# A change to a kernel

A Trainium2 kernel in raw Bass. Each change is traced through the code before it is run; then its result is given, and at the end why.

## The inputs

From the reference program:

~~~python
D_MODEL = 1024
BATCH = 1
SEQ = 512
DEPTH = 1
MIX_WIDTH = D_MODEL
HEAD_DIM = 64
ATT_WIDTH = MIX_WIDTH // 2
ATT_HEADS = ATT_WIDTH // HEAD_DIM
IDX_HEADS = 4
IDX_DIM = HEAD_DIM
TOPK_MAX = 256
Q_BLOCK = 128
ROPE_THETA = 10000.0
INDEXER_SCALE = (IDX_HEADS ** -0.5) * (IDX_DIM ** -0.5)
SSD_WIDTH = MIX_WIDTH - ATT_WIDTH
SSD_HEAD_DIM = 64
SSD_HEADS = SSD_WIDTH // SSD_HEAD_DIM
SSD_GROUPS = 2
D_STATE = 64
CONV_WIDTH = 4
CONV_CH = SSD_WIDTH + 2 * SSD_GROUPS * D_STATE
CHUNK = 128
N_GROUPS_MOE = 4
EXPERTS_PER_GROUP = 4
N_EXPERTS = N_GROUPS_MOE * EXPERTS_PER_GROUP
TOP_K_IN_GROUP = 2
EXPERT_FF = 256
ALPHA = (2 * DEPTH) ** 0.25
BETA = (8 * DEPTH) ** -0.25
LN_EPS = 1e-5
IN_SPLIT_SIZES = (ATT_WIDTH, HEAD_DIM, HEAD_DIM, IDX_HEADS * IDX_DIM, IDX_DIM, IDX_HEADS, SSD_WIDTH, CONV_CH, SSD_HEADS)
IN_WIDTH = sum(IN_SPLIT_SIZES)
IN_SPLIT_POINTS = tuple(int(v) for v in np.cumsum(IN_SPLIT_SIZES)[:-1])
BLOCK = 128
EPS = 1e-6
MLA_HEADS = 8
MLA_NOPE = 64
def setup_inputs(seed=0):
    out = dict(first_inputs(seed))
    for name, value in second_inputs(seed + 1).items():
        if name != "x":
            out[name + "_2"] = value
    return out
def setup_inputs(seed=0):
    import zlib
    import numpy as np
    out = dict(_drawn_inputs(seed))
    spreads = {}
    factors = {'conv_b': 2.947,
     'b_route_group': 4.511,
     'b_route_expert': 4.594,
     'norm_attn_2': 4.921,
     'b_gate_2': 14.94,
     'norm_ckv_2': 3.734,
     'q_norm_mla_2': 5.187,
     'k_norm_mla_2': 4.442,
     'q_norm_dil_2': 4.383,
     'k_norm_dil_2': 5.154,
     'b_router_group_2': 19.601,
     'b_router_expert_2': 30.57,
     'norm_ffn_2': 6.447}
    for name, (base, spread) in spreads.items():
        noise = np.random.default_rng([zlib.crc32(name.encode()), seed]).standard_normal(out[name].shape)
        drawn = base * np.exp(spread * noise) if base else spread * noise
        out[name] = jnp.asarray(drawn.astype(out[name].dtype))
    for name, factor in factors.items():
        out[name] = (out[name] * factor).astype(out[name].dtype)
    return out
~~~

## The kernel

This version passes the check below. Parts that the changes do not touch are left out, as marked.

~~~python
from contextlib import ExitStack, nullcontext
import numpy as np
import concourse.bass as bass
from concourse import mybir
F32 = mybir.dt.float32
BF16 = mybir.dt.bfloat16
F32R = mybir.dt.float32r
I32 = mybir.dt.int32
U32 = mybir.dt.uint32
ALU = mybir.AluOpType
ACT = mybir.ActivationFunctionType
AX = mybir.AxisListType.X
P = 128
SEQ = 512
TT = SEQ // P
DM = 1024
KD = DM // P
# ... lines 18 to 34 left out
S1, S2 = 96, 64
W_SLOTS = 4
SLOTS_2 = 7
def most_tiles(experts, slots):
    return experts + 2 * SEQ // slots
SLOTS1, SLOTS2 = S1 * most_tiles(E1, S1), S2 * most_tiles(E2, S2)
VECS = [("dt_bias", 8), ("a_log", 8), ("d_skip", 8), ("ssd_norm_w", 512), ("ln1_g", DM), ("ln1_b", DM),
        ("b1", G1 + E1), ("ln2_g", DM), ("ln2_b", DM), ("norm_attn", DM), ("norm_ckv", 256),
        ("q_norm_mla", 96), ("k_norm_mla", 96), ("q_norm_dil", 192), ("k_norm_dil", 192),
        ("b_gate", 2 * DM), ("norm_ffn", DM), ("b2", G2 + E2)]
# ... lines 45 to 67 left out
def constants():
# ... lines 69 to 89 left out
    c["half_row"] = 2 * (k[:, None] % S2) + k[:, None] // S2
# ... lines 91 to 111 left out
class Core:
    def __init__(self, nc, ctx, d):
        self.nc, self.ctx, self.d = nc, ctx, d
        self.uid = 0
        self.held = ExitStack()
# ... lines 117 to 120 left out
        self.gather_sems = [ctx.enter_context(nc.semaphore(f"gathered{i}")) for i in range(4 + 2 * TT)]
    def sem(self, name):
        self.uid += 1
        sem = self.held.enter_context(self.nc.semaphore(f"{name}_{self.uid}"))
        self.held_sems.append(sem)
        return sem
    def lasting_sem(self, name):
        return self.ctx.enter_context(self.nc.semaphore(name))
    def retire(self):
        old = self.held, self.held_sems
        self.held, self.held_sems = ExitStack(), []
        return old
    def sb(self, ctx, name, shape, dt=F32, side="left"):
        return ctx.enter_context(self.nc.sbuf_tensor(name, shape, dt, side=side))
    def ps(self, ctx, name, shape=(P, 512), dt=F32):
        return ctx.enter_context(self.nc.psum_tensor(name, list(shape), dt))
    def turned_rows(self, ctx, name):
        self.rows_held = ctx.enter_context(ExitStack())
# ... lines 139 to 171 left out
def transpose_split(k, name, src, dst, blocks):
    nc = k.nc
    with ExitStack() as s:
# ... lines 175 to 199 left out
def transpose_tiles(k, name, src, dst, blocks):
    nc = k.nc
    with ExitStack() as s:
# ... lines 203 to 233 left out
def place_block1(k, ctx):
    k.consts = k.sb(k.ctx, "consts", [P, NCONST])
    k.consts_b = k.sb(k.ctx, "consts_b", [P, NCONST_B], BF16)
    with ExitStack() as over:
        k.w1_over_x = k.sb(over, f"e2_w1_{SLOTS_2 - 1}", [P, KD * 2 * FF])
    k.x1 = k.sb(k.ctx, "x_res", [P, TT, DM])
    k.row_stats = k.sb(k.ctx, "row_stats", [P, TT, 2, 6])
    k.logits = k.sb(k.ctx, "logits", [P, TT, G2 + E2])
    with ExitStack() as over:
        k.w1_over_rows = [k.sb(over, f"e2_w1_{i}", [P, KD * 2 * FF]) for i in (2, 3)]
# ... lines 244 to 253 left out
def front(k, ctx):
# ... lines 255 to 277 left out
    with ExitStack() as s:
# ... lines 279 to 292 left out
        x_in = [k.sem(f"x_in{i}") for i in range(4)]
# ... lines 294 to 309 left out
        with nc.Block() as block:
            @block.sync
            def _(sp):
                sp.dma_start(w_t[:, 0], d["w_in_t"][FIRST[0]]).then_inc(wt_in[0], 16)
                for c in range(4):
                    sp.dma_start(xT[:, 2 * c:2 * c + 2], d["xT"][:, 2 * c:2 * c + 2]).then_inc(x_in[c], 16)
# ... lines 316 to 458 left out
            def _(act):
# ... lines 460 to 485 left out
                for c in range(KD):
                    act.wait_ge(x_in[c // 2], 16)
# ... lines 488 to 638 left out
def attention(k, name, units, out, lanes=2, stats=None, sync=None, aside=None, retired=None, shared=False, fill=0):
# ... lines 640 to 656 left out
    with ExitStack() as s:
# ... lines 658 to 686 left out
        with nc.Block() as block:
# ... lines 688 to 692 left out
            def _(pool):
# ... lines 694 to 696 left out
                if retired is not None:
                    for sem in retired[1]:
# ... lines 699 to 816 left out
    if retired is not None:
        retired[0].close()
def state_space(k, ctx):
# ... lines 820 to 824 left out
    with ExitStack() as s2:
# ... lines 826 to 956 left out
                    pool.tensor_tensor(At[:, u % 2], bc(k.c("after"), 1, 4), bc(A[:, c, 4 * g:4 * g + 4], 2, P),
                                       ALU.mult).then_inc(at_ready, 1)
# ... lines 959 to 1103 left out
                            dve.wait_ge(ydiag_done, u - 1)
                        dve.tensor_tensor(MT[:, u % 2], L[:, u % 2], bc(Gm[:, c % 2, u % 2, :], 1, 4),
                                          ALU.mult).then_inc(mt_ready, 1)
                    if c < TT - 1:
                        inputs(c + 1)
                        masked(c + 1)
                    else:
                        dve.wait_ge(squared, TT - 1)
                        mean_squares(0, TT - 1)
                    dve.wait_ge(ydiag_done, 2 * (c + 1))
                    dve.tensor_tensor(y2[:], y1[:], b_y[:], ALU.add).then_inc(y_free, 1)
                    dve.wait_ge(y_free, c + 1)
                    dve.tensor_tensor(k.y[:, c, :], y2[:], k.sz[:, c, :], ALU.mult).then_inc(y_ready, 1)
                dve.wait_ge(rms_ready, 1)
                step(dve.reciprocal(ms[:, 3, 0:TT - 1], ms[:, 2, 0:TT - 1]))
                normalise(0)
                normalise(1)
                dve.wait_ge(squared, TT)
                mean_squares(TT - 1, TT)
                normalise(2)
                dve.wait_ge(rms_ready, 2)
                step(dve.reciprocal(ms[:, 3, TT - 1:TT], ms[:, 2, TT - 1:TT]))
                normalise(3)
def row_stats(dve, stats, x, half):
    return dve.bn_stats(stats[:, half, :], x[:, half * 512:(half + 1) * 512])
def out_rows(k, name, src, xT, tmp, vecs, loads, router, lg, rows, finished, scale=None, gain_cols=None, early=None, over_rows=None, spill=None):
    nc, x1 = k.nc, k.x1
    centred = gain_cols is None
    W = lg.shape[-1]
    q0, READY = k.chunks_loaded - 2, 4
    gain, shift = vecs
    with ExitStack() as s:
        more = [k.sb(s, f"{name}_more_{x}", [P, 4, 512], F32R) for x in ("hi", "lo")]
        wr, bv = k.sb(s, f"{name}_wr", [P, KD, W]), k.sb(s, f"{name}_bv", [P, W])
        mv = k.sb(s, f"{name}_mv", [P, TT, 2])
        m = k.sb(s, f"{name}_m", [P, 4, TT])
        obank = [k.ps(s, f"{name}_o{i}") for i in range(5)]
        tb = [k.ps(s, f"{name}_t{i}") for i in range(2)]
        lbank = k.ps(s, f"{name}_l")
        (vec_in, wr_in, wr_ready, hi_ready, lo_ready, piece_done, done0, done1, t_done, split_hi, split_lo, taken0, row_ready,
         normed, summed, ms_ready, root, x_turned, xT_a, xT_b, logits, step_d) = (
            k.sem(f"{name}_{n}") for n in ("vec_in", "wr_in", "wr_ready", "hi", "lo", "piece", "done0", "done1", "t_done",
                                           "split_hi", "split_lo", "taken0", "row_ready", "normed", "summed", "ms", "root",
                                           "x_turned", "xT_a", "xT_b", "logits", "step"))
        def piece(part, j):
            return k.w_ring[part][:, j % 8] if j % 8 < 4 else more[part][:, j % 8 - 4]
        def second_bank(tt):
            return obank[4] if tt == 0 else obank[tt - 1]
        def logits_bank(tt):
            return obank[4][:, 0:W] if tt == TT - 1 else lbank[:, tt * W:(tt + 1) * W]
        with nc.Block() as block:
            @block.sync
            def _(sp):
                sp.dma_start(wr[:], router[0]).then_inc(wr_in, 16)
# ... lines 1158 to 1168 stand in the diff
                        over_rows(sp)
                    sp.wait_ge(normed, tt + 1)
                    sp.dma_start(rows[tt * P:(tt + 1) * P, :], finished(tt)).then_inc(k.rows_stored, 16)
                    if spill:
                        sp.dma_start(spill[0][:, tt, :], x1[:, tt, :]).then_inc(spill[1], 16)
            @block.tensor
            def _(pe):
                def turn(b):
                    if b >= 2:
                        pe.wait_ge(split_lo, b - 1)
                    for tt in range(TT):
                        ins = pe.transpose(tb[b % 2][:, tt * P:(tt + 1) * P], src(tt, b), k.c("ident"))
                    ins.then_inc(t_done, 1)
                def turn_row(tt):
                    if centred:
                        pe.wait_ge(normed, tt + 1)
                    else:
                        pe.wait_ge(row_ready, tt + 1)
                    if tt:
                        pe.wait_ge(xT_a, tt)
                        pe.wait_ge(xT_b, tt)
                    for b in range(KD):
                        ins = pe.transpose(tb[b // 4][:, b % 4 * P:(b % 4 + 1) * P], x1[:, tt, b * P:(b + 1) * P],
                                           k.c("ident"))
                    ins.then_inc(x_turned, 1)
                def score(tt):
                    if tt == 0:
                        pe.wait_ge(wr_ready, 1)
                    pe.wait_ge(xT_a, tt + 1)
                    pe.wait_ge(xT_b, tt + 1)
                    for c in range(KD):
                        ins = pe.matmul(logits_bank(tt), xT[:, c, tt * P:(tt + 1) * P], wr[:, c, :],
                                        start=(c == 0), stop=(c == KD - 1))
                    ins.then_inc(logits, 1)
                def passes(out, j, tt):
                    c = j % KD
                    return three_passes(pe, out, (k.xh[:, c, tt * P:(tt + 1) * P], k.xl[:, c, tt * P:(tt + 1) * P]),
                                        (piece(0, j), piece(1, j)), c == 0, c == KD - 1)
                turn(0)
                turn(1)
                for c in range(KD):
                    if c + 2 < KD:
                        turn(c + 2)
                    pe.wait_ge(split_lo, c + 1)
                    if c >= READY:
                        pe.wait_ge(lo_ready, c + 1 - READY)
                    for tt in range(TT):
                        ins = passes(obank[tt][:], c, tt)
                        if c == KD - 1:
                            ins.then_inc(done0, 1)
                        elif tt == TT - 1:
                            ins.then_inc(piece_done, 1)
                for tt in range(TT):
                    if tt:
# ... lines 1223 to 1288 left out
            def _(dve):
# ... lines 1290 to 1307 left out
                def logits_of(tt):
                    dve.wait_ge(logits, max(TT - 1, tt + 1))
                    bank = logits_bank(tt)
                    if centred:
                        step(dve.tensor_tensor(lg[:, tt, :], bank, bv[:], ALU.add))
                    else:
                        step(dve.scalar_tensor_tensor(lg[:, tt, :], bank, m[:, 3, tt:tt + 1], bv[:], ALU.mult, ALU.add))
# ... lines 1315 to 1327 left out
                dve.wait_ge(vec_in, 16 * len(loads))
                for tt in range(TT):
# ... lines 1330 to 1339 left out
                    else:
# ... lines 1341 to 1343 left out
                        dve.tensor_scalar(m[:, 1, tt:tt + 1], m[:, 0, tt:tt + 1], 1.0 / DM, EPS, ALU.mult,
# ... lines 1345 to 1356 left out
def head_rms(k, ctx, name, count, head, then=None):
# ... lines 1358 to 1377 left out
def project(k, name, lhsT, chunks, evac, ahead=0, then=(), after=None, turn=None, aside=None, aside_act=None, load=None, ready=0, prefill=False,
# ... lines 1379 to 1388 left out
    with ExitStack() as s:
# ... lines 1390 to 1394 left out
        afters, first, middle, last = after or (0, None, None, None)
# ... lines 1396 to 1474 left out
                                               (wh[:, j % RING, 0:width[i]], wl[:, j % RING, 0:width[i]]),
                                               c == 0, c == kd - 1)
                            if c < kd - 1 and tt == TT - 1:
                                ins.then_inc(piece_done, 1)
                            elif c == kd - 1 and tt < TT - 1:
                                ins.then_inc(done, 1)
                        if c == kd - 1:
                            ins.then_inc(piece_done, 1)
                        for b in turned_after(j):
                            pe.wait_ge(finished, i)
                            if b >= 2:
                                pe.wait_ge(turn_free, b - 1)
                            for tt in range(TT):
                                a = turn_src(b // 4, tt, b % 4)
                                ins = pe.transpose(tbanks[b % 2][0:a.shape[1], tt * P:(tt + 1) * P], a, k.c("ident"))
                            ins.then_inc(turned, 1)
            @block.vector
            def _(dve):
                step = Chain(dve, step_d)
                def low_turned(first, end):
                    for b in range(first, end):
                        hi, lo = turn_dst(b // 4, b % 4), turn_low(b // 4, b % 4)
                        dve.wait_ge(turn_out, b + 1)
                        dve.tensor_tensor(lo, tbanks[b % 2][:], hi.bitcast(F32), ALU.subtract).then_inc(turn_rest, 1)
                if aside:
                    aside(dve, step)
                for i in range(n):
                    for tt in range(TT):
                        if turn_low and 1 <= i <= turns and tt % 2 == 0:
                            low_turned(4 * (i - 1) + tt, 4 * (i - 1) + tt + 2)
                        if tt < TT - 1:
                            dve.wait_ge(done, i * (TT - 1) + tt + 1)
                        else:
                            dve.wait_ge(piece_done, kd * (i + 1))
                        evac(dve, step, i, tt, banks[(i * TT + tt) % NBANK]).then_inc(free, 1)
                        dve.wait_ge(free, i * TT + tt + 1)
                    if turn_low:
                        dve.sem_inc(finished, 1)
                    if i < afters:
                        if first:
                            first(dve, step, i).then_inc(first_done, 1)
                        else:
                            dve.sem_inc(first_done, 1)
                        if last:
                            dve.wait_ge(middle_done, i + 1)
                            last(dve, step, i)
                            dve.sem_inc(finished, 1)
def expert_weights(k, name, ctx):
    w1 = [k.sb(ctx, f"{name}_w1_{i}", [P, KD * 2 * FF]) for i in range(W_SLOTS)]
    w2 = [k.sb(ctx, f"{name}_w2_{i}", [P, 2 * DM]) for i in range(W_SLOTS)]
    w1_in, w2_in = ([k.sem(f"{name}_{n}{i}") for i in range(W_SLOTS)] for n in ("w1", "w2"))
    return w1, w2, w1_in, w2_in
def first_loads(sp, weights, slots, w_gu, w_dn):
    w1, w2, w1_in, w2_in = weights
# ... lines 1529 to 1535 stand in the diff
    k.gate = k.sb(ctx, f"{name}_gate", [P, 2, TT])
    k.slot = k.sb(ctx, f"{name}_slot", [P, 2, TT], U32)
# ... lines 1538 to 1544 stand in the diff
            k.sb(s, f"{name}_{n}", [P, TT]) for n in ("gmax", "gsum", "gp", "max1", "max2", "gap", "gapexp", "psum",
                                                      "share", "keymax"))
        g_diff, g_exp, g_key, g_hot = (k.sb(s, f"{name}_g{i}", [P, TT, G]) for i in range(4))
        mine, key, hot1, rest, hot2 = (k.sb(s, f"{name}_e{i}", [P, TT, PG]) for i in range(5))
        wide = k.sb(s, f"{name}_wide", [P, TT, G, PG])
        OH = k.sb(s, f"{name}_oh", [P, 2, TT, G, PG])
        picked = k.sb(s, f"{name}_picked", [P, 2, TT, E])
        M, ones, before = (k.sb(s, f"{name}_{n}", shape, BF16) for n, shape in (("m", [P, TT, E]), ("ones", [P, P]),
                                                                              ("before", [P, P])))
        full = k.sb(s, f"{name}_full", [P, J])
        above = k.sb(s, f"{name}_above", [P, E, J])
        past = k.sb(s, f"{name}_past", [P, 2, TT, J])
        extra, cum, base, zero = (k.sb(s, f"{name}_{n}", [P, E]) for n in ("extra", "cum", "base", "zero"))
        cmp = k.sb(s, f"{name}_cmp", [1, NT - E, E])
        tef = k.sb(s, f"{name}_tef", [1, NT - E])
        pos, q, over, tile, own, r, slotf = (k.sb(s, f"{name}_{n}", [P, 2, TT]) for n in ("pos", "q", "over", "tile",
                                                                                         "own", "r", "slotf"))
        ohr = k.sb(s, f"{name}_ohr", [P, 2, TT, S])
        ohj = k.sb(s, f"{name}_ohj", [P, 2, TT, NT])
        empty = k.sb(s, f"{name}_empty", [P, NT])
        rbank, totals, tbank = (k.ps(s, f"{name}_{n}") for n in ("rbank", "totals", "tbank"))
        (step_d, diff_ready, exp_ready, m_ready, rank_done, oh_ready, tok_done, bits_ready, xg_ready, tok_ready) = (
            k.sem(f"{name}_{n}") for n in ("step", "diff", "exp", "mready", "rank", "oh", "tok", "bits", "xg", "tokready"))
        with nc.Block() as block:
            @block.sync
            def _(sp):
                sp.wait_ge(k.rows_stored, 16 * TT)
                loads(sp)
            @block.gpsimd
# ... lines 1574 to 1579 stand in the diff
                pool.wait_ge(xg_ready, 2)
                pool.wait_ge(tok_ready, 1)
                for b in range(2):
                    pool.indirect_dma_start(k.xg[b][:], None, rows, bass.IndirectOffsetOnAxis(
                        ap=k.tok_of[:, b:b + 1], axis=0), bounds_check=SEQ - 1, oob_is_err=False).then_inc(x_in[b], 16)
            @block.tensor
            def _(pe):
                pe.wait_ge(bits_ready, 3)
                pe.wait_ge(m_ready, 1)
                flat = M[:].rearrange("p t e -> p (t e)")
                for tt in range(TT):
                    pe.matmul(totals[:, 0:E], ones[:], M[:, tt, :], start=(tt == 0), stop=(tt == TT - 1))
                pe.matmul(rbank[:, 0:TT * E], before[:], flat, start=True, stop=False)
                for tt in range(1, TT):
                    ins = pe.matmul(rbank[:, tt * E:TT * E], ones[:], flat[:, 0:(TT - tt) * E], start=False, stop=(tt == TT - 1))
                ins.then_inc(rank_done, 1)
                for j in range(2 * TT):
                    i, tt = divmod(j, TT)
                    if tt == 0:
                        pe.wait_ge(oh_ready, i + 1)
                    for g in range(1 if k.y_of is None else 2):
                        ins = pe.matmul(tbank[g * S:(g + 1) * S, 0:NT], ohr[:, i, tt, :], ohj[:, i, tt, :], start=(j == 0),
                                        stop=(j == 2 * TT - 1))
                ins.then_inc(tok_done, 1)
            @block.scalar
            def _(act):
                act.activation(ones[:], k.c("ones"), ACT.Copy).then_inc(bits_ready, 1)
                act.activation(before[:], k.c("before"), ACT.Copy).then_inc(bits_ready, 1)
                act.activation(full[:], k.c("iota")[:, 1:J + 1], ACT.Copy, scale=float(S)).then_inc(bits_ready, 1)
                act.wait_ge(diff_ready, 1)
                act.activation(g_exp[:], g_diff[:], ACT.Exp).then_inc(exp_ready, 1)
                act.wait_ge(diff_ready, 2)
                act.activation(gap_exp[:], gap[:], ACT.Exp).then_inc(exp_ready, 1)
            @block.vector
            def _(dve):
                step = Chain(dve, step_d)
                def first_best(x, best, down, key, onehot, n):
                    step(dve.reduce_max(best[:], x, AX))
                    step(dve.tensor_tensor(key, x, bc(best[:], 2, n), ALU.is_equal))
                    step(dve.tensor_tensor(key, key, down, ALU.mult))
                    step(dve.reduce_max(key_max[:], key, AX))
                    step(dve.tensor_tensor(onehot, key, bc(key_max[:], 2, n), ALU.is_equal))
                def down(n):
                    return bc(k.c("down")[:, P - n:P], 1, TT)
                def choose(i, hot):
                    step(dve.tensor_tensor(OH[:, i], bc(g_hot[:], 3, PG), bc(hot[:], 2, G), ALU.mult))
                step(dve.memset(zero[:], 0.0))
                gl = lg[:, :, 0:G]
                first_best(gl, group_max, down(G), g_key[:], g_hot[:], G)
                dve.tensor_tensor(g_diff[:], gl, bc(group_max[:], 2, G), ALU.subtract).then_inc(diff_ready, 1)
                step(dve.tensor_tensor(wide[:], lg[:, :, G:W].rearrange("p t (g e) -> p t g e", g=G),
                                       bc(g_hot[:], 3, PG), ALU.mult))
                step(dve.reduce_sum(mine[:], wide[:].rearrange("p t g e -> p t e g"), AX))
                first_best(mine[:], first_max, down(PG), key[:], hot1[:], PG)
                step(dve.scalar_tensor_tensor(rest[:], hot1[:], NEG, mine[:], ALU.mult, ALU.add))
# ... lines 1635 to 1656 left out
                step(dve.tensor_scalar(over[:], q[:], 1.0, None, ALU.min))
                step(dve.tensor_tensor(tile[:], tile[:], own[:], ALU.subtract))
                step(dve.tensor_tensor(tile[:], tile[:], over[:], ALU.mult))
# ... lines 1660 to 1688 left out
    retired[0].close()
# ... lines 1690 to 1694 left out
def experts(k, name, E, S, x_in, rows, w_gu, w_dn, out_rows, weights, late, tail):
    nc = k.nc
    NT, R = most_tiles(E, S), W_SLOTS
    w1, w2, w1_in, w2_in = weights
    with ExitStack() as s:
        xg = k.xg
# ... lines 1701 to 1705 left out
        y = [k.sb(s, f"{name}_y{i}", [S, DM]) for i in range(2)]
# ... lines 1707 to 1741 left out
        with nc.Block() as block:
            @block.sync
            def _(sp):
                used = sp.value_load(k.used[0:1, 0:1], min_val=E, max_val=NT)
                def load(e, i, b):
                    t = R * i + b
                    sp.wait_ge(gu_done, t - (R - 1))
                    sp.dma_start(w1[b][:], w_gu[bass.ds(e, 1)].rearrange("a p n -> (a p) n")).then_inc(w1_in[b], 16)
                    sp.wait_ge(w2_lo, t - (R - 1))
                    sp.dma_start(w2[b][:], w_dn[bass.ds(e, 1)].rearrange("a p n -> (a p) n")).then_inc(w2_in[b], 16)
# ... lines 1752 to 1755 left out
                sp.wait_ge(x_in[0], 16)
                first_loads(sp, weights, late, w_gu, w_dn)
# ... lines 1758 to 1765 left out
            def _(pool):
                used = pool.value_load(k.used[0:1, 0:1], min_val=E, max_val=NT)
                def tile(i, b, more):
                    t = R * i + b
                    if not isinstance(t, int) or t >= 2:
# ... lines 1771 to 1774 left out
                        pool.indirect_dma_start(xg[b % 2][:], None, rows, bass.IndirectOffsetOnAxis(
                            ap=idx[b % 2][:], axis=0), bounds_check=SEQ - 1, oob_is_err=False).then_inc(x_in[b % 2], 16)
# ... lines 1777 to 1782 left out
            def _(pe):
                used = pe.value_load(k.used[0:1, 0:1], min_val=E, max_val=NT)
                def turn_x(t, b, n):
                    pe.wait_ge(x_in[b % 2], 16 * n + 16)
# ... lines 1787 to 1789 left out
                    for c in range(KD):
                        ins = pe.transpose(xbank[c * 2 // KD][:, c * S % XH:c * S % XH + S],
                                           xg[b % 2][:, c * P:(c + 1) * P], k.c("ident")[0:S, 0:S])
# ... lines 1793 to 1811 left out
                def tile(i, b, more):
                    t = R * i + b
                    pe.wait_ge(w1_in[b], 16 * i + 16)
# ... lines 1815 to 1831 left out
            def _(dve):
# ... lines 1833 to 1845 left out
                def tile(i, b, more):
# ... lines 1847 to 1851 left out
                    dve.tensor_tensor(w2_part(k.xl, b, 0), w2[b][:].rearrange("p (q n) -> p q n", q=4),
# ... lines 1853 to 1870 left out
            def _(act):
# ... lines 1872 to 1886 left out
                def tile(i, b, more):
# ... lines 1888 to 1894 left out
                    act.wait_ge(w2_in[b], 16 * i + 16)
                    if not isinstance(t, int) or t >= 2:
                        act.wait_ge(y_done, t - 1)
                    act.activation(w2_part(k.xh, b, 0), w2[b][:].rearrange("p (q n) -> p q n", q=4),
# ... lines 1899 to 1910 left out
        self.of = [t % slots if t < E else (t - E) % spares for t in range(NT)]
        self.turn = [self.of[:t].count(self.of[t]) for t in range(NT)]
        self.last = [max([u for u in range(t) if self.of[u] == self.of[t]], default=None) for t in range(NT)]
def experts_moving(k, name, E, S, x_in, rows, w_gu, w_dn, out_rows, weights, late, tail):
    nc = k.nc
    w1, w2, w1_in, w2_in = weights
# ... lines 1917 to 1921 left out
    YG = DM // GROUPS
    with ExitStack() as s:
        xg = k.xg
# ... lines 1925 to 1948 left out
        with nc.Block() as block:
            @block.sync
            def _(sp):
                used = sp.value_load(k.used[0:1, 0:1], min_val=E, max_val=NT)
                def load(e, t):
                    b, u = slot.of[t], slot.last[t]
                    sp.wait_ge(gu_done, u + 1)
                    sp.dma_start(w1[b][:], w_gu[bass.ds(e, 1)].rearrange("a p n -> (a p) n")).then_inc(w1_in[b], 16)
                    sp.wait_ge(y_done, u + 1)
                    sp.dma_start(w2[b][:], w_dn[bass.ds(e, 1)].rearrange("a p n -> (a p) n")).then_inc(w2_in[b], 16)
                sp.wait_ge(x_in[0], 16)
# ... lines 1960 to 1969 left out
            def _(pool):
# ... lines 1971 to 1978 left out
                def tile(t, more):
                    if t >= 2:
                        pool.wait_ge(x_turned, t - 1)
                        pool.indirect_dma_start(xg[t % 2][:], None, rows, bass.IndirectOffsetOnAxis(
                            ap=k.tok_of[:, t:t + 1], axis=0), bounds_check=SEQ - 1, oob_is_err=False).then_inc(
                                x_in[t % 2], 16)
# ... lines 1985 to 1999 left out
            def _(pe):
                used = pe.value_load(k.used[0:1, 0:1], min_val=E, max_val=NT)
                def turn_x(t):
                    pe.wait_ge(x_in[t % 2], 16 * (t // 2) + 16)
# ... lines 2004 to 2006 left out
                    for c in range(KD):
                        ins = pe.transpose(xbank[c * 2 // KD][:, c * S % XH:c * S % XH + S],
                                           xg[t % 2][:, c * P:(c + 1) * P], k.c("ident")[0:S, 0:S])
# ... lines 2010 to 2025 left out
                def down(t):
                    b = slot.of[t]
                    pe.wait_ge(w2_in[b], 16 * slot.turn[t] + 16)
# ... lines 2029 to 2031 left out
                    for m in range(2):
                        for c in range(2):
                            ins = pe.matmul(ybank[t % 2][m * S:(m + 1) * S, :], hT[:, c * S:(c + 1) * S],
                                            w2[b][:, c * DM + m * 512:c * DM + (m + 1) * 512], start=(c == 0), stop=(c == 1))
                    ins.then_inc(y_done, 1)
                def tile(t, more):
                    pe.wait_ge(w1_in[slot.of[t]], 16 * slot.turn[t] + 16)
# ... lines 2039 to 2107 left out
class CombineOut:
    def __init__(self, k, name, out_rows, room, back, spilled, free_from, out):
        self.k, self.out_rows, self.back, self.spilled, self.free_from, self.out = k, out_rows, back, spilled, free_from, out
        self.rows = [room[j // 4][:, j % 4 * DM:(j % 4 + 1) * DM] for j in range(2 * TT)]
        self.x = back[:].rearrange("p (t n) -> p t n", t=TT)
        self.row_in, self.row_base = k.gather_sems[4:], list(k.gathered[4:])
# ... lines 2114 to 2141 left out
class Combine:
    def __init__(self, k, name, out_rows, room, x, out):
        self.k, self.out_rows, self.x, self.out = k, out_rows, x, out
        self.rows = [room[j // 4][:, j % 4 * DM:(j % 4 + 1) * DM] for j in range(2 * TT)]
        self.row_in, self.row_base = k.gather_sems[4:], list(k.gathered[4:])
# ... lines 2147 to 2170 left out
class CombineAndNorm:
    def __init__(self, k, name, out_rows, room, scale, vecs, then):
        self.k, self.out_rows, self.scale, self.then = k, out_rows, scale, then
        self.rows = [room[j // 4][:, j % 4 * DM:(j % 4 + 1) * DM] for j in range(2 * TT)]
        self.row_in, self.row_base = k.gather_sems[4:], list(k.gathered[4:])
# ... lines 2176 to 2249 left out
    def add(self, dve, banks):
        k, m = self.k, self.m
        step, x = Chain(dve, self.step_d), k.x1
        def mean_square(tt):
            dve.wait_ge(self.squared, tt + 1)
            dve.tensor_scalar(m[:, 4, tt:tt + 1], m[:, 3, tt:tt + 1], 1.0 / DM, EPS, ALU.mult, ALU.add).then_inc(
# ... lines 2256 to 2306 left out
def angles(k, dve, step, pi32, pos, work, cos, sin):
# ... lines 2308 to 2311 left out
    ang, turns, over = work
# ... lines 2313 to 2319 left out
    step(dve.tensor_scalar(over[:], cos[:], float(np.pi), -2 * float(np.pi), ALU.is_gt, ALU.mult))
    step(dve.tensor_tensor(cos[:], cos[:], over[:], ALU.add))
    step(dve.tensor_scalar(cos[:], cos[:], EDGE, -EDGE, ALU.min, ALU.max))
    return dve.tensor_scalar(sin[:], sin[:], EDGE, -EDGE, ALU.min, ALU.max)
def latent_projections(k, v, qT, kT):
# ... lines 2325 to 2332 left out
    with ExitStack() as s:
# ... lines 2334 to 2646 left out
def latent_attention(k):
    nc, d = k.nc, k.d
    with ExitStack() as s:
# ... lines 2650 to 2660 left out
        retired = k.retire()
        attention(k, "mlaatt", units, lambda g: k.o_mla[:, order[g], :].rearrange("p (h d) -> p h d", h=8), lanes=1,
                  retired=retired, fill=4)
# ... lines 2664 to 2669 left out
def dilated_attention(k, ctx):
    nc, d = k.nc, k.d
    NG, NU = len(DIL), TT * 8
    with ExitStack() as s:
        with ExitStack() as over:
            k.oT_over_raw = [k.sb(over, f"oT_{x}", [P, 4, SEQ], F32R, side="right") for x in ("dil_hi", "mla_lo", "dil_lo")]
# ... lines 2676 to 2690 left out
        for turn, g in enumerate(DIL_ORDER):
            fold = DIL[g][1] > 1
            with ExitStack() as s1:
# ... lines 2694 to 2723 left out
                    sp.wait_ge(folded_out, 2 * TT * 16)
                    for f in (1, 2):
                        sp.dma_start(o_raw[:, f], d["folded"][f - 1].rearrange("(t p) n -> p t n", p=P)).then_inc(
                            folded_in, 16)
                retired = None if turn == 1 else k.retire()
                attention(k, f"dilatt{g}", units, lambda t: o_raw[:, g, t, 0:512].rearrange("p (h d) -> p h d", h=8),
                          stats=[lambda j, count=1, a=a: o_raw[:, g, j // 8, a + j % 8:a + j % 8 + 2 * count - 1:2]
                                 for a in (512, 520)],
                          sync=store if fold else load_back, retired=retired, fill=4)
def merged_branches(k, ctx):
    nc = k.nc
    NG = len(DIL)
    o_raw = k.o_raw
    nmax, den = (o_raw[:, :, :, a:a + 8] for a in (512, 520))
    diff, e, part = (k.sb(ctx, f"merge_{n}", [P, NG, TT, 8]) for n in ("diff", "e", "part"))
    least, total, inv = (k.sb(ctx, f"merge_{n}", [P, TT, 8]) for n in ("least", "total", "inv"))
    tmp = k.sb(ctx, "merge_tmp", [P, 512])
    diff_ready, e_ready = k.sem("merge_diff"), k.sem("merge_e")
    def weights(act):
        act.wait_ge(diff_ready, 1)
        act.activation(e[:], diff[:], ACT.Exp).then_inc(e_ready, 1)
    def merge(dve, step):
        dve.wait_ge(k.folded_in, 2 * 16)
        step(dve.tensor_tensor(least[:], nmax[:, 0], nmax[:, 1], ALU.min))
        step(dve.tensor_tensor(least[:], least[:], nmax[:, 2], ALU.min))
        for g in range(NG):
            ins = dve.tensor_tensor(diff[:, g], least[:], nmax[:, g], ALU.subtract)
            if g < NG - 1:
                step(ins)
        ins.then_inc(diff_ready, 1)
        dve.wait_ge(e_ready, 1)
        for g in range(NG):
            step(dve.tensor_tensor(part[:, g], e[:, g], den[:, g], ALU.mult))
        step(dve.reduce_sum(total[:], part[:].rearrange("p g t h -> p t h g"), AX))
        step(dve.reciprocal(inv[:], total[:]))
        for g in range(NG):
            step(dve.tensor_tensor(e[:, g], e[:, g], inv[:], ALU.mult))
        for tt in range(TT):
            o = k.o_dil[:, tt, :].rearrange("p (h d) -> p h d", h=8)
            t3 = tmp[:].rearrange("p (h d) -> p h d", h=8)
            for g in range(NG):
                w = bc(e[:, g, tt, :], 2, HD)
                x = o_raw[:, g, tt, 0:512].rearrange("p (h d) -> p h d", h=8)
                step(dve.tensor_tensor(t3 if g else o, x, w, ALU.mult))
                if g:
                    step(dve.tensor_tensor(o, o, t3, ALU.add))
    return merge, weights
def second_block(k):
    nc, d = k.nc, k.d
    stage, last = ExitStack(), k.ctx.enter_context(ExitStack())
    k.sb(stage, "block2_w_room", [P, 2, KD, 512])
    k.sb(stage, "block2_ring_room", [P, 2, 4, 512])
    with ExitStack() as s:
        branches, folds = ExitStack(), ExitStack()
# ... lines 2778 to 2783 stand in the diff
        oT_lo = k.oT_over_raw[1:]
        last_gate = k.lasting_sem("last_gate")
        with ExitStack() as s1:
            bg = k.sb(s1, "gate_bias", [P, 2 * DM])
            bg_in = k.sem("gate_bias_in")
            def load_bias(sp):
                sp.dma_start(bg[:], k.vec("b_gate")).then_inc(bg_in, 16)
            def half(i):
                return gates[:, i // 2, :, i % 2 * 512:(i % 2 + 1) * 512]
            def add_bias(dve, step, i, tt, bank):
                if (i, tt) == (0, 0):
                    dve.wait_ge(bg_in, 16)
                return dve.tensor_tensor(half(i)[:, tt], bank[:], bg[:, i * 512:(i + 1) * 512], ALU.add)
            def sigmoid(act, i):
                return act.activation(half(i), half(i), ACT.Sigmoid)
            merge, weights = merged_branches(k, s1)
            project(k, "gates", k.xs_lhs, columns(d["w_gates"], 512), add_bias, ahead=2,
                    then=columns(d["w_o_mla"], 512), after=(3, None, sigmoid, None), aside=merge, aside_act=weights, load=load_bias,
                    turn=(2, lambda i, tt, b: (k.o_mla, k.o_dil)[i][:, tt, b * P:(b + 1) * P], lambda i, b: oT_hi[i][:, b, :]),
                    turn_low=lambda i, b: oT_lo[i][:, b, :], ready=4, prefill=True)
        folds.close()
        def gated(dve, step, j, tt, bank):
            i = j // 2
            x, y = (gates[:, n, tt, j % 2 * 512:(j % 2 + 1) * 512] for n in (i, 0))
            if j == 3:
                dve.wait_ge(last_gate, 1)
            ins = dve.tensor_tensor(x, x, bank[:], ALU.mult)
            if i:
                step(ins)
                ins = dve.tensor_tensor(y, y, x, ALU.add)
            return ins
        project(k, "w_o", lambda tt, c, j: tuple(x[j // 2][:, c, tt * P:(tt + 1) * P] for x in (oT_hi, oT_lo)),
                columns(d["w_o_mla"], 512) + columns(d["w_o_dil"], 512), gated, ahead=2, then=columns(d["w_out2"], 512),
                aside_act=lambda act: sigmoid(act, 3).then_inc(last_gate, 1), ready=4, prefill=True, by_chunk=True)
        turned.close()
        branches.close()
        lg = k.logits
        early = [[k.sb(last, f"e2_{n}_{i}", [P, size], side="right") for i in range(2)]
                 for n, size in (("w1", KD * 2 * FF), ("w2", 2 * DM))]
        gain_cols = k.sb(s, "ffn_gain_t", [P, KD])
        k.rows_stored = k.lasting_sem("r2_rows_stored")
        w1_in, w2_in = ([k.lasting_sem(f"e2_{n}{i}") for i in range(SLOTS_2)] for n in ("w1", "w2"))
# ... lines 2826 to 2831 stand in the diff
        out_rows(k, "out2", lambda tt, b: gates[:, 0, tt, b * P:(b + 1) * P], k.w[:, (k.chunks_loaded - 2) % 2],
# ... lines 2833 to 2839 stand in the diff
    with ExitStack() as s:
# ... lines 2841 to 2851 stand in the diff
            sp.dma_start(w2[5][:], d["dn2"][5]).then_inc(w2_in[5], 16)
            sp.wait_ge(x_spilled, 16 * TT)
# ... lines 2854 to 2860 stand in the diff
def first_block(k):
    nc, d = k.nc, k.d
    with ExitStack() as s:
        place_block1(k, s)
        k.weight_buffers(s, "block1")
        front(k, s)
        state_space(k, s)
        att = k.sb(s, "att1", [P, TT, 512])
        units, retired = [], k.retire()
        bias_step, bias_ready = k.sem("bias_step"), k.sem("bias_ready")
        order = (2, 1, 0, 3)
        for tt in order:
            w = (tt + 1) * P
            for h in range(H1):
                r = slice(HD * (h % 2), HD * (h % 2) + HD)
                units.append(dict(q=k.ropeT[r, h // 2, tt * P:w], keys=k.ropeT[r, 4, 0:w],
                                  masks=[(k.cb("ident_b"), k.key_bias[:, tt, 0:w], 0, w)],
                                  values=[k.v[:, b, 0:HD] for b in range(tt + 1)]))
        units[(TT - 1) * H1]["wait"] = (bias_ready, 1)
        def best_of_last(dve, st):
            n = st - (st + 1) // 4
            if st % 4 == 3 or n >= k.best_rounds:
                return
            k.best_round(dve, Chain(dve, bias_step, 2 * n))
            if n == k.best_rounds - 1:
                k.last_biases(dve).then_inc(bias_ready, 1)
        blank_out, x_nat_in = k.sem("blank_out"), k.sem("x_nat_in")
        def load_beside(sp, out_free):
            for chunk in columns(d["w_out"], 512):
                k.load_chunk(sp, chunk)
            sp.dma_start(k.x1[:], d["x_nat"]).then_inc(x_nat_in, 16)
            sp.wait_ge(x_nat_in, 16)
            first = min(E1 * S1, E2 * S2)
            spare = d["slots"][first:, :].rearrange("(n p) (a f) -> n p a f", p=P, f=256)
            for i in range(spare.shape[0]):
                sp.dma_start(spare[i], bc(k.blank[:], 1, DM // 256)).then_inc(blank_out, 16)
            sp.wait_ge(blank_out, 16 * spare.shape[0])
        attention(k, "dsa", units, lambda g: att[:, order[g], :].rearrange("p (h d) -> p h d", h=8),
                  sync=load_beside, aside=best_of_last, retired=retired, shared=True)
        cat = lambda tt, b: att[:, tt, b * P:(b + 1) * P] if b < 4 else k.y[:, tt, (b - 4) * P:(b - 3) * P]
        lg = k.logits[:, :, 0:G1 + E1]
        k.rows_stored = k.lasting_sem("r1_rows_stored")
        free = k.xbcT[:].rearrange("p c n -> p (c n)")
        gain, shift = free[:, 0:DM], free[:, DM:2 * DM]
        out_rows(k, "out1", cat, k.w[:, (k.chunks_loaded - 2) % 2], k.sz[:].rearrange("p (a t) n -> p a (t n)", a=2),
                 (gain, shift), [(gain, k.vec("ln1_g")), (shift, k.vec("ln1_b"))], (d["w_route1"], k.vec("b1")), lg,
                 d["rows"], lambda tt: k.x1[:, tt, :], scale=ALPHA)
    s, retired = ExitStack(), k.retire()
    with ExitStack() as early:
        k.weight_buffers(early, "block2")
    weights = expert_weights(k, "e1", s)
    with s:
        vecs = (k.sb(s, "ln2_vecs", [P, 3, DM]), k.sb(s, "ln2_mv", [P, TT, 2]), k.sb(s, "ln2_m", [P, 7, TT]))
        route(k, "r1", E1, G1, S1, lg, s, lambda sp: first_loads(sp, weights, range(2), d["gu1"], d["dn1"]), retired,
              d["rows"], k.gather_sems[0:2])
        experts(k, "e1", E1, S1, k.gather_sems[0:2], d["rows"], d["gu1"], d["dn1"], d["slots"][0:SLOTS1, :], weights,
                range(2, W_SLOTS), CombineAndNorm(k, "c1", d["slots"][0:SLOTS1, :], weights[0][2:4], ALPHA, vecs,
                                                  mla_chunks(d)[0:2]))
def program(nc, d):
    with ExitStack() as ctx:
# ... lines 2921 to 2923 left out
def lay_out(a):
    f = np.float32
    A = {n: np.asarray(v) for n, v in a.items()}
    L = {n: (v[0] if v.ndim > 1 else v) for n, v in A.items() if n not in ("x", "positions_2")}
    o = {}
    x = A["x"][0]
    o["x_nat"] = x.reshape(TT, P, DM).transpose(1, 0, 2)
    o["xT"] = x.T.reshape(KD, P, SEQ).transpose(1, 0, 2)
    w = L["w_in"]
    rows = lambda m: m.reshape(-1, P, m.shape[1]).transpose(1, 0, 2)
    q, kk, vv, iq, ik, iw, z, xbc, dt = np.split(w, np.cumsum([512, 64, 64, 256, 64, 4, 512, 768]), axis=1)
    spare = np.zeros((DM, P - FEW), f)
# ... lines 2936 to 2942 left out
    def expert(wg, wu, wd, groups=1):
        E = wg.shape[0]
        parts = [m.reshape(E, DM, groups, 1, FF // groups) for m in (wg, wu)]
        gu = np.concatenate(parts, 3).reshape(E, KD, P, 2 * FF).transpose(0, 2, 1, 3).reshape(E, P, -1)
        return gu, wd.reshape(E, 2, P, DM).transpose(0, 2, 1, 3).reshape(E, P, -1)
    o["gu1"], o["dn1"] = expert(L["w_gate"], L["w_up"], L["w_down"])
    o["gu2"], o["dn2"] = expert(L["w_gate_2"], L["w_up_2"], L["w_down_2"], P // S2)
# ... lines 2950 to 2956 left out
    w2 = L["w_in_2"]
    o["w_mla"] = rows(w2[:, 0:MLA_COLS])
    o["w_dil"] = rows(w2[:, MLA_COLS:MLA_COLS + 9 * 512])
    o["w_gates"] = rows(w2[:, MLA_COLS + 9 * 512:])
# ... lines 2961 to 2967 left out
def kernel(**inputs):
# ... lines 2969 to 2975 left out
    d["rows"] = nc.dram_tensor("token_rows", (SEQ, DM), F32, kind="Internal").ap()
    d["slots"] = nc.dram_tensor("slot_rows", (max(SLOTS1, SLOTS2), DM), F32, kind="Internal").ap()
    d["x_rows"] = nc.dram_tensor("x_rows", (P, TT, DM), F32, kind="Internal").ap()
    d["folded"] = nc.dram_tensor("folded_rows", (2, SEQ, 528), F32, kind="Internal").ap()
    d["out"] = nc.dram_tensor("out", (SEQ, DM), F32, kind="ExternalOutput").ap()
    program(nc, d)
    r = run_bass_kernel_spmd(nc, [arrays], core_ids=[0])
    return r.results[0]["out"].reshape(1, SEQ, DM)
~~~

## The check

Each version is built for the chip and then run in the instruction-level simulator with its race detector on. The run must end, and the outputs must be finite and agree with the reference within bounds. A version can fail by a data race, a semaphore race, a deadlock, NaN or inf, wrong values, a read of memory that it has not written, or a refusal by the build. The simulator fills memory that was never written with NaN and refuses most reads of bytes that still belong to an earlier tile. The race detector takes semaphore waits and drains, with what follows from them, as order. Queue order serves between TensorE's matmuls and transposes, except in the row-tile case below; on another engine it does not order a compute instruction's write after an earlier compute instruction's read, whatever the distance. It also counts as data races, when nothing orders them, two engines on one PSUM bank and 32-partition quadrant, reads included; two matmuls from different row tiles of one tiling mode into one bank and quadrant; and two Pool instructions in which different Q7 cores both read or both write the same 16 partitions, the cores being counted from each operand's start partition. A wait on an engine's compute instruction covers its earlier compute instructions. Most reads of SBUF or PSUM bytes last written under another tensor's name are refused, padding included.

## Change 1, to the kernel above

~~~diff
--- before.py
+++ after.py
@@ -1158,11 +1158,10 @@
                 sp.dma_start(bv[:], router[1]).then_inc(wr_in, 16)
                 if not centred:
                     sp.dma_start(gain_cols[0], gain_cols[1]).then_inc(wr_in, 16)
+                    early(sp)
                     sp.wait_ge(lo_ready, 2 * KD - READY)
                 for to, of in loads:
                     sp.dma_start(to, of).then_inc(vec_in, 16)
-                if early:
-                    early(sp)
                 for tt in range(TT):
                     if over_rows and tt == TT - 1:
                         sp.wait_ge(done1, TT)
@@ -1529,7 +1528,7 @@
     for e in slots:
         sp.dma_start(w1[e][:], w_gu[e]).then_inc(w1_in[e], 16)
         sp.dma_start(w2[e][:], w_dn[e]).then_inc(w2_in[e], 16)
-def route(k, name, E, G, S, lg, ctx, loads, retired, rows, x_in):
+def route(k, name, E, G, S, lg, ctx, loads, retired, rows, x_in, xg=None):
     nc = k.nc
     PG, NT, W = E // G, most_tiles(E, S), G + E
     J = -(-SEQ // S) - 1
@@ -1538,7 +1537,7 @@
     k.tok_of = k.sb(ctx, f"{name}_tok_of", [S, NT], U32)
     k.y_of = k.sb(ctx, f"{name}_y_of", [P, NT], U32) if 2 * S == P else None
     k.exp_of = k.sb(ctx, f"{name}_exp_of", [1, NT - E], I32)
-    k.xg = [k.sb(ctx, f"{name}_xg{i}", [S, DM]) for i in range(2)]
+    k.xg = xg or [k.sb(ctx, f"{name}_xg{i}", [S, DM]) for i in range(2)]
     k.used = k.sb(ctx, f"{name}_used", [1, 1], I32)
     with ExitStack() as s:
         (group_max, group_sum, group_p, first_max, second_max, gap, gap_exp, pair_sum, share, key_max) = (
@@ -1574,6 +1573,8 @@
             def _(pool):
                 for sem in retired[1]:
                     pool.sem_clear(sem)
+                if xg:
+                    pool.wait_ge(k.rows_stored, 16 * TT)
                 for x in k.xg:
                     pool.memset(x[:], 0.0).then_inc(xg_ready, 1)
                 pool.wait_ge(k.rows_stored, 16 * TT)
@@ -2778,6 +2779,9 @@
         k.o_mla, k.o_dil = (k.sb(branches, n, [P, TT, 512], side="right") for n in ("o_mla", "o_dil"))
         latent_attention(k)
         dilated_attention(k, folds)
+        with ExitStack() as over:
+            k.sb(over, "gates_room", [P, TT, DM])
+            w2_over_gates = [k.sb(over, f"e2_w2_{i}", [P, 2 * DM]) for i in (2, 3)]
         gates = k.sb(s, "gates", [P, 2, TT, DM])
         turned = ExitStack()
         oT_hi = [k.sb(turned, "oT_mla_hi", [P, 4, SEQ], F32R), k.oT_over_raw[0]]
@@ -2826,6 +2830,10 @@
         spare = k.w[:, 1 - (k.chunks_loaded - 2) % 2].rearrange("p c n -> p (c n)")
         gain = spare[:, 0:DM]
         x_spilled = k.lasting_sem("x_spilled")
+        def load_early(sp):
+            first_loads(sp, early + [w1_in, w2_in], range(2), d["gu2"], d["dn2"])
+            for e in (2, 3):
+                sp.dma_start(w2_over_gates[e - 2][:], d["dn2"][e]).then_inc(w2_in[e], 16)
         def load_over_rows(sp):
             for e in (2, 3):
                 sp.dma_start(k.w1_over_rows[e - 2][:], d["gu2"][e]).then_inc(w1_in[e], 16)
@@ -2833,7 +2841,7 @@
                  spare[:, DM:2 * DM].unsqueeze(1), (gain, None), [(gain, k.vec("norm_ffn"))],
                  (d["w_route2"], k.vec("b2")), lg, d["rows"], lambda tt: gates[:, 0, tt, :],
                  gain_cols=(gain_cols[:], d["ffn_gain_t"]),
-                 early=lambda sp: first_loads(sp, early + [w1_in, w2_in], range(2), d["gu2"], d["dn2"]),
+                 early=load_early,
                  over_rows=load_over_rows, spill=(d["x_rows"], x_spilled))
     stage.close()
     k.rows_held.close()
@@ -2841,11 +2849,12 @@
         for i in (2, 3):
             k.sb(s, f"e2_w1_room_{i}", [P, KD * 2 * FF])
         w1 = early[0] + k.w1_over_rows + [k.sb(s, f"e2_w1_{i}", [P, KD * 2 * FF]) for i in range(4, SLOTS_2 - 1)] + [k.w1_over_x]
-        w2 = early[1] + [k.sb(s, f"e2_w2_{i}", [P, 2 * DM]) for i in range(2, SLOTS_2)]
+        w2 = early[1] + w2_over_gates + [k.sb(s, f"e2_w2_{i}", [P, 2 * DM]) for i in range(4, SLOTS_2)]
+        xg = [k.sb(s, f"r2_xg{i}", [S2, DM]) for i in range(2)]
+        for i in (2, 3):
+            k.sb(s, f"e2_w2_room_{i}", [P, 2 * DM])
         weights = w1, w2, w1_in, w2_in
         def rest_of_loads(sp):
-            for e in (2, 3):
-                sp.dma_start(w2[e][:], d["dn2"][e]).then_inc(w2_in[e], 16)
             first_loads(sp, weights, range(4, 5), d["gu2"], d["dn2"])
             sp.dma_start(w1[5][:], d["gu2"][5]).then_inc(w1_in[5], 16)
         def late(sp):
@@ -2854,7 +2863,7 @@
             first_loads(sp, weights, range(6, SLOTS_2), d["gu2"], d["dn2"])
         slots = d["slots"][0:SLOTS2, :]
         route(k, "r2", E2, G2, S2, lg, s, rest_of_loads,
-              k.retire(), d["rows"], k.gather_sems[2:4])
+              k.retire(), d["rows"], k.gather_sems[2:4], xg)
         back = Slots(E2, E2, SLOTS_2, 4).of.index(4, E2 - SLOTS_2)
         experts_moving(k, "e2", E2, S2, k.gather_sems[2:4], d["rows"], d["gu2"], d["dn2"], slots, weights, late,
                        CombineOut(k, "c2", slots, w1[2:4], w1[4], d["x_rows"], back + 1, d["out"]))
~~~

### Trace

1. Hunks in order.
   - `out_rows`: `early(sp)` moves into the `not centred` branch, ahead of `sp.wait_ge(lo_ready, 2 * KD - READY)`.
   - `route`: gains `xg=None`, and `k.xg = xg or [...]`.
   - `route` Pool: waits on `rows_stored` before the memsets when `xg` is given.
   - `second_block`: `gates_room` (16 KiB) and `w2_over_gates` (2 × 8 KiB, names `e2_w2_2`, `e2_w2_3`) share a closed stack just before `gates`.
   - `load_early`: loads experts 0 and 1, then `dn2` 2 and 3.
   - Second stack: `w2` is rebuilt, `xg` is placed, and two 8 KiB rooms follow. `rest_of_loads` drops `dn2` 2 and 3, and `xg` is passed to `route`.

2. Calls of `early`. `out1` passes neither `gain_cols` nor `early`, so `centred` is true and the branch with `early(sp)` is skipped. `out2` passes both. No call of None arises.

3. Where `w2_over_gates` lies. `gates_room` is `[P, TT, DM]`: 4 × 1024 × 4 = 16384 bytes. Each w2 tile is 2048 × 4 = 8192 bytes. `gates` is `[P, 2, TT, DM]`, 32768 bytes, taken from the same point once the `over` stack has closed. The two tiles therefore cover bytes 16384 to 32767, which is exactly `gates[:, 1]`.

4. Does `out_rows` still use `gates[:, 1]`? `src` is `gates[:, 0, tt, ...]`, and `finished` is `gates[:, 0, tt, :]`. `tmp` is `spare[:, DM:2 * DM]`, and xT is a half of `k.w`. The spill reads `x1`. Nothing printed in this block touches half 1.

5. Last users of half 1 before the DMA. `gated` at j = 2, 3 reads and writes `gates[:, 1, tt, ...]` on Vector, and `sigmoid(act, 3)` writes `half(3)` on Scalar. Vector at j = 3 waits on `last_gate`. Both are in the `w_o` project's Block, which is left before the `out2` Block starts. The DMA has no wait of its own, so it rests on the Block edge. That edge already carries first accesses to reused memory on which no DMA is still in flight: `wr` and `bv` are loaded at once into bytes from closed stacks such as `turned`. No DMA that reads or writes `gates[:, 1]` appears in the printed lines.

6. The moved loads of experts 0 and 1 used to follow `lo_ready` ≥ 12. Does that wait protect their destination? The tiles are on the right side, in `last`, and stay allocated while `more`, `wr`, `gates` and `k.w` are live, so they overlap none of these. The older owners there include `o_mla`, `o_dil` and `oT_over_raw`. Their last readers are the `w_o` matmuls, which belong to the previous Block. The `folded` stores are covered by `sp.wait_ge(folded_out, 2 * TT * 16)`, and the loads back by `dve.wait_ge(k.folded_in, 2 * 16)`. The `lo_ready` wait still stands before the `vec_in` loads into `spare`, which is what it guards.

7. Do the rooms land on the same bytes? Call B the left position after `logits`, where `w1_over_rows` begins.
   - During block 2, the turned rows xh and xl take 32 KiB, to B+32. `block2_w_room` is 2·8·512·4 = 32 KiB, to B+64. `block2_ring_room` is 2·4·512·4 = 16 KiB, to B+80. `gates` is then B+80 to B+112, and half 1 is B+96 to B+112.
   - In the second stack, the w1 rooms reach B+32. `e2_w1_4` and `e2_w1_5` reach B+64. `e2_w2_4` to `e2_w2_6` are 24 KiB, to B+88. `xg` is 2 × 4 KiB, to B+96. The w2 rooms are B+96 to B+112.
   
   The rooms match half 1 exactly. The placement of the rows is in omitted lines, but `over_rows` writes there only after `done1`, as an overlay of xh and xl requires. `folds` is closed while `gates` lives and its overlay has `side="right"`, so nothing of it is expected below `gates`.

8. `xg` now covers B+88 to B+96, inside `gates[:, 0]` (B+80 to B+96), specifically rows tt = 2 and 3. The stores of `finished(2)` and `finished(3)` read those bytes by DMA and may outlast the Block. Pool executes `pool.wait_ge(k.rows_stored, 16 * TT)`, which is 64. Four stores give 16 each, so 64 is the whole total and no partial count can satisfy it; the Trainium skill's DMA page says only the full count means that all has landed. The memset cannot overtake those reads.

9. Other tiles moved by the new layout. `w2[4]` is at B+64 to B+72, the former ring, and `w1[4]` is in the former `k.w`. Both load after the Block edge and after sync's own `rows_stored` wait. `w2[6]`, B+80 to B+88, covers `gates[:, 0, 0:2]` and loads in `late`, later still. `w2[5]` is over the ring, also later. `gate`, `slot`, `tok_of` and the rest start at B+112, over `gain_cols`, `more` and similar. Those hold data consumed in the previous Block.

10. Names. `e2_w2_2` and `e2_w2_3` are written by the early DMAs and read through the same handles in `down`. The rooms are never written. `e2_w2_i` in the second stack runs from 4, so no name is created twice. `xg` keeps the names `r2_xg0` and `r2_xg1`, and is not made again in `route`. Each is fully memset before the gathers, which wait for `xg_ready` ≥ 2.

11. Semaphore counts. For t = 2, `down` waits for `w2_in[2]` ≥ 16. One DMA gives 16 now, as one did before. Slot 3 is alike. A reload waits `y_done` ≥ u + 1 first, and the reader of the first load precedes `y_done`, so increments of two loads do not mix. These are lasting semaphores, outside `held_sems`, so the `sem_clear` loop over `retired[1]` does not touch them.

12. Can anything hang? The early DMAs carry no waits. Sync then waits for `lo_ready`, which needs pieces loaded earlier and `split_lo`, not these loads. In `route`, Pool's new wait depends on DMAs issued in the previous Block. Its own later wait for the same value is then already met.

13. Shapes and space. `dn2[e]` is `[P, 2048]`, matching `[P, 2 * DM]`. `early + [w1_in, w2_in]` unpacks into four. The second stack holds the same tiles in another order: w2 2 and 3 become rooms of equal size and `xg` moves out of `route`. The sum does not grow.

14. Weighing. No fault was found. The riskiest new access is the `xg` memset over gate rows still being stored, closed by `pool.wait_ge(k.rows_stored, 16 * TT)`. Next is the early w2 DMA over `gates[:, 1]`, closed by the Block edge after `gated`. The address match depends partly on omitted placements, though the printed sizes agree to the byte. The forecast is a pass.

Verdict before the run: it passes the check (chance of passing: 87 in 100).

### Result

The version passed the check.

## Why change 1 passed

A near version failed with a data race:

~~~text
RaceCondition: Single-core race (core 0)
WRITE(r2_xg0) without proper synchronization with prior op READ(gates) that updates r2_rows_stored to 48, but this WRITE only waited on r2_rows_stored >= 0 since its last clear or decrement (11 increments before that are not counted). The prior op is SDMA packets on HWDGE queue of SP (qSPDynamicHW) engines 0,1,2,3,4,5,6,7,8,9,10,11,12,13,14,15 (#136 on engine 0).
[cut]
~~~

From that version to this one:

~~~diff
--- before.py
+++ after.py
@@ -1574,4 +1574,6 @@
                 for sem in retired[1]:
                     pool.sem_clear(sem)
+                if xg:
+                    pool.wait_ge(k.rows_stored, 16 * TT)
                 for x in k.xg:
                     pool.memset(x[:], 0.0).then_inc(xg_ready, 1)
~~~

The change moves `xg` out of `route` and places it before the two 8 KiB rooms. By the printed sizes, `xg[0]` then starts 8 KiB into `gates[:, 0]`, on the bytes of row block `tt` = 2. Those bytes are still the source of `sp.dma_start(rows[tt * P:(tt + 1) * P, :], finished(tt)).then_inc(k.rows_stored, 16)`, which can be in flight after the `out2` Block ends.

The near version lacks only `if xg: pool.wait_ge(k.rows_stored, 16 * TT)`, so its Pool memsets come before the existing wait. Its message names exactly this pair: WRITE(`r2_xg0`) against READ(`gates`), the read being the one that raises `r2_rows_stored` to 48. That is the third store, `tt` = 2, with the write having waited for 0.

With the added line the memset waits for 64, the total of all four stores. The rule comes from the DMA skill page, where only the full count means every engine has finished; the message itself shows only that the write had waited for none of it.

Before the change `xg` followed `w2` 2 to 6, 40 KiB above the second w1 pair, so it began past `gates[:, 0]`. Its place protected it there. The other new overlay, `w2_over_gates` on `gates[:, 1]`, starts after the `w_o` project's Block and no printed line of `out_rows` uses that half.

The trace in hindsight. The forecast was right, and step 8 decided it: it found the stores of `tt` = 2 and 3 under `xg` and the wait for 64 that covers them. The 48 in the near version's message confirms step 7's placement of `xg[0]` on `tt` = 2.

Step 6 has one false statement. Of `o_mla`, `o_dil` and `oT_over_raw` it says "Their last readers are the `w_o` matmuls"; `o_mla` and `o_dil` are last read by the transposes of `project(k, "gates", ...)`, one project earlier. The conclusion stands.

Step 5 also names the wrong bytes for `wr` and `bv`. By the printed sizes `turned` holds only the 8 KiB `oT_mla_hi` on the left, at B+112 to B+120, and `gain_cols` and the 16 KiB of `more` come before `wr`, so `wr` and `bv` begin past B+128, over tiles of other closed stacks such as `s1`. Its point, that the Block edge already covers first writes to reused bytes on which no DMA is still in flight, does not depend on this.

Steps 6 and 7 rest partly on left-out placements, and steps 5 and 6 on the Block edge. The pass settles these for the simulator; a chip was not run.

To carry over. When a buffer is moved onto bytes that an earlier stage still stores by DMA, check that its first write, a memset included, waits for the full count of those stores. A wait placed only before a later gather does not cover the memset.
